# A change to a kernel

A Trainium2 kernel in raw Bass. Each change is traced through the code before it is run; then its result is given, and at the end why.

## The inputs

From the reference program:

~~~python
D_MODEL = 1024
BATCH = 1
SEQ = 256
DEPTH = 2
N_A_LAYERS = DEPTH // 2
N_B_LAYERS = DEPTH - N_A_LAYERS
D_FF = 2816
EPS = 1e-6
NEG = -1e30
M_HEADS = 8
M_DV = D_MODEL // M_HEADS
M_DQK = M_DV // 2
M_CHUNK = 64
N_QH = 16
N_KVH = 4
HEAD_DIM = 64
CMP_BLOCK = 32
CMP_STRIDE = 16
CMP_HIDDEN = 256
SEL_BLOCK = 64
SEL_TOPK = 16
WINDOW = 512
Q_BLOCK = 64
FORCE_SCORE = 1e4
N_MIXERS = 4
BLOCK_Q = 128
LN_EPS = 1e-5
RMS_EPS = 1e-6
DN_ALPHA = (2 * DEPTH) ** 0.25
DN_BETA = (8 * DEPTH) ** -0.25
ROPE_THETA = 500000.0
ROPE_FRACTION = 4
FOX_HEADS = 8
FOX_HEAD_DIM = D_MODEL // FOX_HEADS
DSA_HEADS = 8
DSA_HEAD_DIM = D_MODEL // DSA_HEADS
DSA_ROPE_DIM = DSA_HEAD_DIM // ROPE_FRACTION
DSA_NOPE_DIM = DSA_HEAD_DIM - DSA_ROPE_DIM
DSA_KV_RANK = 128
IDX_HEADS = 8
IDX_DIM = 64
IDX_ROPE_DIM = IDX_DIM // ROPE_FRACTION
TOPK_MAX = 256
RWKV_HEAD_DIM = 64
RWKV_HEADS = D_MODEL // RWKV_HEAD_DIM
RWKV_DECAY_LORA = 64
RWKV_AAA_LORA = 64
RWKV_GN_EPS = 64e-5
RET_HEADS = 4
def setup_inputs(seed=0):
    out = dict(first_inputs(seed))
    for name, value in second_inputs(seed + 1).items():
        if name != "x":
            out[name + "_2"] = value
    return out
def setup_inputs(seed=0):
    import zlib
    import numpy as np
    out = dict(_drawn_inputs(seed))
    spreads = {}
    factors = {'ffn_norm': 2.954,
     'a_g_head': 5.048,
     'kv_norm': 8.0,
     'cmp_pe': 8.0,
     'k_norm': 8.0,
     'b_q_norm': 8.0,
     'dsa_kv_norm_g_2': 8.0}
    for name, (base, spread) in spreads.items():
        noise = np.random.default_rng([zlib.crc32(name.encode()), seed]).standard_normal(out[name].shape)
        drawn = base * np.exp(spread * noise) if base else spread * noise
        out[name] = jnp.asarray(drawn.astype(out[name].dtype))
    for name, factor in factors.items():
        out[name] = (out[name] * factor).astype(out[name].dtype)
    return out
~~~

## The kernel

This version passes the check below. Parts that the changes do not touch are left out, as marked.

~~~python
from contextlib import ExitStack
import numpy as np
import concourse.bass as bass
from concourse import mybir
F32 = mybir.dt.float32
F32R = mybir.dt.float32r
U32 = mybir.dt.uint32
I32 = mybir.dt.int32
ALU = mybir.AluOpType
ACT = mybir.ActivationFunctionType
AX = mybir.AxisListType.X
P = 128
D = 1024
T = 256
KT = D // P
# ... lines 16 to 26 left out
HEADS = 8
# ... lines 28 to 67 left out
        return [(rows(w, 0, KT, c0, n), KT * n)]
    return [(rows(w, 4 * a, 4, c0, n), 4 * n) for a in range(2)]
def out_pieces(w):
    return [(rows(w, 2 * a, 2, 0, D), 2 * D) for a in range(4)]
def program(nc, a, out):
    A_CHUNK, B_CHUNK = "A", "B"
    stages = {
        "mlstm": (a["a_w_in"][0], [(A_CHUNK, 2048, 16), (A_CHUNK, 2064, 512), (A_CHUNK, 2576, 512),
# ... lines 76 to 84 stand in the diff
    order = ["ffn0", "mlstm", "mlstm_out", "ffn1", "kv", "ffn2", "nsa", "nsa_out", "ffn3",
             "fox", "fox_out", "dsa", "dsa_out"]
    outs = {"mlstm_out": a["a_w_out"][0], "nsa_out": a["b_w_out"][0], "fox_out": a["fox_w_out_2"],
            "dsa_out": a["dsa_w_out_2"]}
    first_piece, first_chunk, pieces = {}, {}, []
    n_chunks = 0
    for name in order:
        first_piece[name] = len(pieces)
        first_chunk[name] = n_chunks
# ... lines 94 to 97 left out
        else:
            w, chunks = stages[name]
# ... lines 100 to 103 left out
    with ExitStack() as ctx:
# ... lines 105 to 149 left out
        arena = sb("arena", [P, AW])
# ... lines 151 to 213 left out
        f_qT, f_kT, f_v, f_gate, d_sel = carve(0, 2048, 2048, 2048, 2048, 384)
        f_qT = f_qT.rearrange("p (k t) -> p k t", k=KT)
        f_kT = f_kT.rearrange("p (k t) -> p k t", k=KT)
        f_v = f_v.rearrange("p (s d) -> p s d", s=NT)
        f_gate = f_gate.rearrange("p (k t) -> p k t", k=KT)
        f_cm = xs[:, :, :].rearrange("p t d -> p (t d)").rearrange("p (h s) -> p h s", h=HEADS)
        z_mix = scr[:, :].rearrange("p (k t) -> p k t", k=KT)
        f_f = n_cm[:, 0:16].rearrange("p (t c) -> p t c", t=NT)
# ... lines 222 to 264 left out
        chunk_act = sem("chunk_act")
        chunk_dve = sem("chunk_dve")
# ... lines 267 to 285 left out
        pv_done = sem("pv_done")
        z_raw = sem("z_raw")
# ... lines 288 to 304 left out
        turns = ["ffn0", "mlstm", "mlstm_out", "ffn1", "kv", "ffn2", "nsa", "ffn3", "fox", "dsa"]
# ... lines 306 to 308 left out
        comes_from = {"mlstm": "ffn0", "ffn1": "mlstm_out", "kv": "ffn1", "ffn2": "ffn1", "nsa": "ffn2",
                      "ffn3": "nsa_out", "fox": "ffn3", "dsa": "ln0"}
        then_turns = {"ffn0": "mlstm", "mlstm_out": "ffn1", "ffn1": "kv", "ffn2": "nsa", "nsa_out": "ffn3",
                      "ffn3": "fox"}
        whole_banks = ("fox", "dsa")
# ... lines 314 to 338 left out
        unit0 = {"nsa": 0, "fox": 16, "dsa": 20}
        units = {"nsa": [(t, g, b) for t in range(NT) for g in range(KVH) for b in range(2)],
                 "fox": [(t, g, 0) for t in range(NT) for g in range(2)],
                 "dsa": [(t, g, 0) for t in range(NT) for g in range(2)]}
        unit_t = [t for st in ("nsa", "fox", "dsa") for t, _, _ in units[st]]
        zstage = {"nsa": 0, "fox": 1, "dsa": 2}
# ... lines 345 to 351 left out
        def chunk_end(stage, c):
            return first_piece[stage] + sum(2 if n * KT > PIECE else 1 for _, _, n in stages[stage][1][:c + 1])
        def piece_end(stage):
            later = [p for p in first_piece.values() if p > first_piece[stage]]
            return min(later) if later else NP
# ... lines 357 to 361 left out
        def cmp_piece(kv):
            return first_piece["ffn2"] + in_piece(2, cmp_after[kv]) + 2
        def out_of(f, i):
            return 3 * i + 4 + inserted(f, i + 2) if i < NI - 1 else 3 * i + 2 + inserted(f, NI)
        def turn_bank(name, t, w):
            if name == "mlstm_out":
                return 4 + 2 * t + w
            return w if t and name != "dsa" else 6 + w
        q_bank = (0, 1, 4, 5)
# ... lines 371 to 377 stand in the diff
            return P * j if i < 2 else place(j, T)
        def place(j, w):
            return 512 * (j % 2) + w * (j // 2)
        index_parts = [(0, (0, 2, 4, 6)), (0, (1, 3, 5, 7)), (1, (0, 2)), (1, (4, 6)), (1, (1, 3)), (1, (5, 7))]
        def second_tiles(u):
            return sum(unit_t[:u + 1])
        O_ps = PS[:, 6:8, :].rearrange("p b (k t) -> p (b k) t", t=P)
# ... lines 385 to 387 left out
        def _(sp):
# ... lines 389 to 392 left out
            for name in order:
                p0 = first_piece[name]
                if not name.startswith("ffn"):
                    for p in range(p0, piece_end(name)):
# ... lines 397 to 444 left out
        def _(pool):
# ... lines 446 to 471 left out
            for i, name in enumerate(["fox_out", "dsa_out"]):
# ... lines 473 to 481 left out
        def _(pe):
# ... lines 483 to 497 left out
            def turn_h(name, t, w):
                if name == "ffn2" and t:
                    pe.wait_ge(chunk_act, first_chunk["kv"] + 3)
                    pe.wait_ge(chunk_dve, first_chunk["kv"] + 3)
# ... lines 502 to 546 left out
            def ffn(f, during=None):
                name = f"ffn{f}"
                p0, n0 = first_piece[name], f * NI
# ... lines 550 to 612 left out
                in_half(NI - 1, 0)
                in_half(NI - 1, 1)
                out_step(NI - 2, lambda: turn_g(NI - 1))
                out_step(NI - 1)
            def chunk(stage, c, then=None):
                kind, _, n = stages[stage][1][c]
                q = first_chunk[stage] + c
# ... lines 620 to 626 stand in the diff
                ps = [(end - 1, 8)] if whole else [(end - 2, 4), (end - 1, 4)]
                pe.wait_ge(lo_done, end)
                if c == 0:
                    banks = []
                    for w in range(2):
                        wh, wl = parts_n(end - 1, 8, n) if whole else parts_n(end - 2 + w, 4, n)
                        k0 = 4 * w if whole else 0
# ... lines 634 to 647 left out
                tiles = range(NT) if kind == A_CHUNK else range(n // P)
                for m in tiles:
                    for i, (p, kn) in enumerate(ps):
                        wh, wl = parts_n(p, kn, n)
                        if kind == A_CHUNK:
# ... lines 653 to 671 left out
            def out_part(name, t, i):
                p = first_piece[name] + i
# ... lines 674 to 687 left out
            def out_stage(name, between=None):
                for t in range(NT):
                    if name != "mlstm_out":
                        pe.wait_ge(z_ready, 2 * zstage[name[:3]] + t + 1)
                    for i in range(4):
                        out_part(name, t, i)
                        if t == 0 and i == 1 and between:
                            between()
                        if t == 1 and i == 2 and name in then_turns:
                            for w in range(2):
                                turn_h(then_turns[name], 0, w)
# ... lines 699 to 706 left out
            def attend(stage, scores, values, finish=None):
                todo, u0 = units[stage], unit0[stage]
                def score(i):
                    t, g, b = todo[i]
                    u, w = u0 + i, P * (todo[i][0] + 1)
                    if i >= 2:
                        pe.wait_ge(masked, 4 * (u - 1))
                    bank = PS[:, 2 * (u % 2):2 * (u % 2) + 2, :].rearrange("p b n -> p (b n)")
                    for j in range(4):
                        last = scores(bank[:, place(j, w):place(j, w) + w], t, g, b, j, w)
                    last.then_inc(s_ready, 1)
                def turn_p(i):
                    u, t = u0 + i, todo[i][0]
                    pe.wait_ge(scaled, 4 * (u + 1))
                    if u:
                        pe.wait_ge(pt_act, u)
                    if second_tiles(u - 1) and u:
                        pe.wait_ge(pt_dve, second_tiles(u - 1))
                    for s in range(t + 1):
                        for j in range(4):
                            last = tr(PS[:, 4 + s, j * P:j * P + P], t_S[:, u % 2, j, s * P:s * P + P], ident)
                    last.then_inc(pt_ps, 1)
                def value(i):
                    u, (t, g, b) = u0 + i, todo[i]
                    pe.wait_ge(pt_act, u + 1)
                    if t:
                        pe.wait_ge(pt_dve, second_tiles(u))
                    if i and todo[i - 1][0] != t:
                        if finish:
                            finish(0)
                        pe.wait_ge(z_ready, 2 * zstage[stage] + 1)
                    values(t, g, b, t_PT[:, u % 2, :, :, :]).then_inc(pv_done, 1)
                score(0)
                for i in range(len(todo)):
                    if i + 1 < len(todo):
                        score(i + 1)
                    if i:
                        value(i - 1)
                    turn_p(i)
                value(len(todo) - 1)
            def attend_four(stage, scores, values, fill, uv=None):
                u0, name = unit0[stage], f"{stage}_out"
                def score(i):
                    t, g = i // 2, i % 2
                    w = P * (t + 1)
                    if t:
                        pe.wait_ge(masked, 4 * (u0 + 2))
                        pe.wait_ge(chunk_dve, first_chunk[stage] + len(stages[stage][1]))
# ... lines 755 to 770 left out
                def value(i):
# ... lines 772 to 775 left out
                    values(t, g, 0, t_PT[:, u % 2, :, :, :]).then_inc(pv_done, 1)
# ... lines 777 to 803 left out
            def per_head_values(V):
                def values(t, g, b, PT):
                    for j in range(4):
                        for s in range(t + 1):
                            last = mm(O_ps[:, 4 * g + j, :], V(s, 4 * g + j), PT[:, s, j, :],
                                      start=s == 0, stop=s == t, skip_group_check=True)
                    return last
                return values
# ... lines 812 to 822 left out
            pe.wait_ge(chunk_act, first_chunk["mlstm"] + 1)
            pe.wait_ge(chunk_dve, first_chunk["mlstm"] + 1)
# ... lines 825 to 835 left out
            chunk("mlstm", 4)
# ... lines 837 to 845 left out
            chunk("mlstm", 5)
            for j in range(2, 4):
                rows_of_heads(f"m_M{j}", grow[3], j)
            chunk("mlstm", 6)
# ... lines 850 to 866 left out
            pe.wait_ge(chunk_act, first_chunk["mlstm"] + 7)
            pe.wait_ge(chunk_dve, first_chunk["mlstm"] + 7)
# ... lines 869 to 877 left out
            out_stage("mlstm_out")
            ffn(1)
            chunk("kv", 0)
            chunk("kv", 1)
            chunk("kv", 2, "ffn2")
# ... lines 883 to 945 left out
            for c in range(3):
                chunk("nsa", c)
# ... lines 948 to 974 left out
            def n_values(t, g, b, PT):
                if b == 0:
                    for jj in range(2):
                        mm(O_ps[:, 2 * g + jj, :], VB[:, g, jj, :], n_cpT[:, t, g, :], start=jj == 0, stop=False,
                           skip_group_check=True)
                for s in range(t + 1):
                    for par_ in range(2):
                        last = mm(O_ps[64 * par_:64 * par_ + 64, 2 * g:2 * g + 2, :],
                                  VTS[:, b, s, HD * g:HD * g + HD], PT[:, s, par_:4:2, :], start=False,
                                  stop=b == 1 and s == t, skip_group_check=True)
                return last
# ... lines 986 to 1020 stand in the diff
                for c in range(3):
                    n, end = stages["dsa"][1][c][2], chunk_end("dsa", c)
                    if t == 0:
                        pe.wait_ge(lo_done, end)
                    for i in range(2):
                        if t == 0 and c == 2 and i == 1:
                            for w in range(2):
# ... lines 1028 to 1053 left out
            chunk("dsa", 3)
# ... lines 1055 to 1076 left out
            chunk("dsa", 4)
            pe.wait_ge(q_norm, 2)
            pe.wait_ge(chunk_act, first_chunk["dsa"] + 4)
            pe.wait_ge(chunk_dve, first_chunk["dsa"] + 4)
# ... lines 1081 to 1103 left out
            def uv(t):
                pe.wait_ge(ol_ready, t + 1)
                for hh in range(HEADS):
                    last = mm(O_ps[:, hh, :], d_wuv[:, hh, :], d_ol[:, hh, :], start=True, stop=True,
                              skip_group_check=True)
                last.then_inc(uv_done, 1)
            attend_four("dsa", d_scores, per_head_values(lambda s, hh: d_ckr[:, s, 0:P]), lambda: chunk("dsa", 5), uv)
        @block.scalar
        def _(act):
# ... lines 1113 to 1119 left out
            def hi(p, n=PIECE):
                act.wait_ge(landed[p % SLOTS], 32 * (p // SLOTS + 1))
                A(whi[:, p % SLOTS, 0:n], raw[:, p % SLOTS, 0:n], ACT.Copy).then_inc(hi_done, 1)
            def split_to(p_end):
                for p in range(split[0], min(p_end, NP)):
                    hi(p, pieces[p][1] if pieces[p] else PIECE)
                split[0] = max(split[0], min(p_end, NP))
# ... lines 1127 to 1132 left out
            def x_hi(name, t):
                for w in range(2):
                    act.wait_ge(turned, 4 * turns.index(name) + 2 * t + w + 1)
                    if name in gains:
                        for k in range(4):
                            last = A(XH[:, 4 * w + k, t * P:t * P + P], PS[:, turn_bank(name, t, w), k * P:k * P + P], ACT.Identity,
                                     scale=par[:, gains[name] + 4 * w + k:gains[name] + 4 * w + k + 1])
                    else:
                        last = A(XH[:, 4 * w:4 * w + 4, t * P:t * P + P],
                                 PS[:, turn_bank(name, t, w), :].rearrange("p (k t) -> p k t", k=4), ACT.Copy)
                    last.then_inc(turned_hi, 1)
            def turn(name, out=None):
                if out:
                    split_to(piece_end(out) + AHEAD - 1)
# ... lines 1147 to 1149 left out
                if out:
                    split_to(piece_end(out) + AHEAD)
# ... lines 1152 to 1156 left out
            def ffn(f, during=None):
                p0, n0 = first_piece[f"ffn{f}"], f * NI
                def exps(t, i):
# ... lines 1160 to 1163 left out
                    A(ffe[:, t, :], PS[:, 4 + t, 0:FC], ACT.Sigmoid, scale=rn[:, t:t + 1]).then_inc(exp_done, 1)
                def g_hi(i):
                    act.wait_ge(g_turned, n0 + i + 1)
                    to = GHz if i == NI - 1 else GH
                    A(to[:, :, :].rearrange("p k t -> p (k t)"), PS[:, 6, :], ACT.Copy).then_inc(gh_done, 1)
# ... lines 1169 to 1186 left out
            def even_bank(stage, c):
                split_to(min(chunk_end(stage, c) + AHEAD, first_piece["dsa_out"] + (4 if c == 5 else 1))
                         if stage == "dsa" else chunk_end(stage, c) + AHEAD)
                act.wait_ge(chunk_ps, first_chunk[stage] + c + 1)
                return bank_of(stage, c, 0)
# ... lines 1192 to 1194 left out
            def two(x):
                return x.rearrange("p (m t) -> p m t", m=2)
            def attend(stage, finish):
                todo, u0 = units[stage], unit0[stage]
                def exps(i):
                    u, w = u0 + i, P * (todo[i][0] + 1)
                    for j in range(4):
                        c = 4 * u + j
                        act.wait_ge(masked, c + 1)
                        A(t_S[:, u % 2, j, 0:w], t_S[:, u % 2, j, 0:w], ACT.Exp, scale=-1.0, bias=nmin[:, c:c + 1],
                          accum_out=zsum[:, c:c + 1]).then_inc(expd, 1)
                exps(0)
                for i in range(len(todo)):
                    if i + 1 < len(todo):
                        exps(i + 1)
                    act.wait_ge(pt_ps, u0 + i + 1)
                    A(t_PT[:, (u0 + i) % 2, 0, :, :].rearrange("p j t -> p (j t)"), PS[:, 4, :], ACT.Copy)\
                        .then_inc(pt_act, 1)
                    if i and todo[i - 1][0] != todo[i][0]:
                        finish(0, u0 + i)
                finish(1, u0 + len(todo))
            def exps_four(stage, i):
                u, w = unit0[stage] + i, P * (i // 2 + 1)
                for j in range(4):
                    c = 4 * u + j
                    act.wait_ge(masked, c + 1)
                    A(t_S[:, u % 2, j, 0:w], t_S[:, u % 2, j, 0:w], ACT.Exp, scale=-1.0, bias=nmin[:, c:c + 1],
                      accum_out=zsum[:, c:c + 1]).then_inc(expd, 1)
            def first_of_pt(stage, i):
                u = unit0[stage] + i
                act.wait_ge(pt_ps, u + 1)
                A(t_PT[:, u % 2, 0, :, :].rearrange("p j t -> p (j t)"), PS[:, 4 + i if i < 2 else 4, :], ACT.Copy)\
                    .then_inc(pt_act, 1)
            def z_parts(stage):
                def finish(t, _):
                    act.wait_ge(z_raw, 2 * (zstage[stage] - 1) + t + 1)
                    A(XH[:, :, t * P:t * P + P], z_mix, ACT.Copy).then_inc(z_hi, 1)
                return finish
# ... lines 1233 to 1239 left out
            split_to(1)
            x_hi("ffn0", 1)
            split_to(2)
# ... lines 1243 to 1249 left out
            o = even_bank("mlstm", 0)
            A(m_g[:, 0, :], o[:, 0:16], ACT.Identity, scale=rn[:, 0:1]).then_inc(chunk_act, 1)
            for c in (1, 2):
                o = even_bank("mlstm", c)
                A(m_og[:, 0, 512 * (c - 1):512 * c], o, ACT.Identity, scale=rn[:, 0:1]).then_inc(chunk_act, 1)
# ... lines 1255 to 1257 left out
            def log_forget(n):
                act.wait_ge(for_act, for_act_no[f"abs{n}"])
                A(grow[2], grow[2], ACT.Sigmoid, scale=-1.0).then_inc(by_act, 1)
            log_forget(0)
            act.wait_ge(chunk_act, first_chunk["mlstm"] + 3)
            act.wait_ge(chunk_dve, first_chunk["mlstm"] + 3)
            A(m_og, m_og, ACT.Sigmoid).then_inc(by_act, 1)
            o = even_bank("mlstm", 3)
            A(m_v[:, 0, 0:4, 0:P], o.rearrange("p (h d) -> p h d", h=4), ACT.Identity, scale=r2[:, 0:1]).then_inc(chunk_act, 1)
            o = side("m_floor")
            A(m_floor, o[:, 0:16].rearrange("p (t h) -> p t h", t=NT), ACT.Exp, scale=-1.0).then_inc(side_act, 1)
            o = even_bank("mlstm", 4)
            A(m_v[:, 0, 4:8, 0:P], o.rearrange("p (h d) -> p h d", h=4), ACT.Identity, scale=r2[:, 0:1]).then_inc(chunk_act, 1)
            def decay(j):
                o = side(f"m_M{j}")
                act.wait_ge(side_dve, looks(side_no["m_a"], "dve"))
                for i in range(2):
                    hh = 2 * j + i
                    A(m_E[:, hh, 0:T], o[:, i * T:i * T + T], ACT.Sigmoid, scale=-1.0, bias=m_a[:, 0, hh:hh + 1])
                    last = A(m_E[:, hh, T:384], o[:, i * T + P:i * T + T], ACT.Sigmoid, scale=-1.0,
# ... lines 1278 to 1281 left out
            o = even_bank("mlstm", 5)
            A(m_qT[:, 0:2, :], two(o), ACT.Copy).then_inc(chunk_act, 1)
            decay(2)
            decay(3)
            o = even_bank("mlstm", 6)
            A(m_kT[:, 0:2, :], two(o), ACT.Copy).then_inc(chunk_act, 1)
# ... lines 1288 to 1301 left out
            o = even_bank("kv", 0)
            A(v_cd[:, 0, :, :, :], dup8(o), ACT.Identity, scale=rn[:, 0:1]).then_inc(chunk_act, 1)
            def kv_halves(c):
                o = even_bank("kv", c)
                A(v_k[:, c - 1, 0, :, :], o[:, 0:256].rearrange("p (h d) -> p h d", h=KVH), ACT.Identity, scale=rn[:, 0:1])
                A(VTS[:, c - 1, 0, :], o[:, 256:512], ACT.Identity, scale=rn[:, 0:1]).then_inc(chunk_act, 1)
            def shifted(name, c):
                o = side(name)
                A(v_ct[0:64, 2 * c:2 * c + 2, :], two(o)[0:64, :, :], ACT.Copy)
                A(v_ct[64:128, 2 * c:2 * c + 2, 0:T - 1], two(o)[64:128, :, 1:T], ACT.Copy).then_inc(side_act, 1)
# ... lines 1312 to 1314 left out
            def block_hi(kv):
# ... lines 1316 to 1320 left out
                A(FH[:, :, :, 0:NCMP], v_fs, ACT.Copy).then_inc(by_act, 1)
# ... lines 1322 to 1324 left out
            def compressing(i, t):
# ... lines 1326 to 1329 left out
                elif t == 0 and i in (2, 3):
                    c = 2 * (i - 2)
                    o, b = side(f"kt{c}"), i - 2
                    A(KTS[:, b, 0:2, :], two(o), ACT.Identity, scale=par[:, R_KN + 1 + b:R_KN + 2 + b]).then_inc(side_act, 1)
# ... lines 1334 to 1337 left out
                elif (i, t) == (5, 1):
                    o = side("c0T")
                    A(v_scT[:, :, :].rearrange("p k m -> p (k m)"), o[:, 0:256], ACT.Copy).then_inc(side_act, 1)
# ... lines 1341 to 1344 left out
                elif (i, t) == (8, 1):
                    o = side("c1T")
                    for k in range(2):
                        src = o[:, k * P:k * P + P].rearrange("p (g n) -> p g n", g=KVH)
                        last = A(v_rep[:, k, :, :, :], src.unsqueeze(2).to_broadcast([P, KVH, 4, 32]), ACT.Copy)
# ... lines 1350 to 1353 left out
            for c in (0, 1):
                o = even_bank("nsa", c)
                A(xs[:, 0, 512 * c:512 * c + 512], o, ACT.Identity, scale=rn[:, 0:1]).then_inc(chunk_act, 1)
            o = even_bank("nsa", 2)
            A(n_gt[:, 0, :], o[:, 0:48], ACT.Identity, scale=rn[:, 0:1]).then_inc(chunk_act, 1)
            act.wait_ge(chunk_act, first_chunk["nsa"] + 3)
            act.wait_ge(chunk_dve, first_chunk["nsa"] + 3)
            A(n_gt, n_gt, ACT.Sigmoid).then_inc(by_act, 1)
            for j in (0, 2):
                act.wait_ge(q_ps, j + 1)
                A(n_qT[:, 2 * j:2 * j + 2, :], two(PS[:, 4 + j, :]), ACT.Identity, scale=qgain[:, 0:1])\
                    .then_inc(qT_act, 1)
            act.wait_ge(cs_neg, 1)
            A(n_cs, n_cs, ACT.Exp, scale=-1.0).then_inc(cs_exp, 1)
            act.wait_ge(cs_ps, 3)
            A(n_cpT[:, 0, :, :].rearrange("p g q -> p (g q)"), PS[:, 4, :], ACT.Copy).then_inc(cs_exp, 1)
            def n_finish(t, u):
                act.wait_ge(pv_done, u)
                A(XH[:, :, t * P:t * P + P], O_ps, ACT.Copy).then_inc(z_hi, 1)
            attend("nsa", n_finish)
            turn("ffn3", "nsa_out")
# ... lines 1375 to 1402 stand in the diff
                    .then_inc(by_act, 1)
            first = first_piece["dsa"]
            split_to(first + 3)
            deviation("ln0", 0)
            x_hi("dsa", 0)
            split_to(first + 5)
            deviation("ln0", 1)
            split_to(first + 7)
            x_hi("dsa", 1)
            act.wait_ge(chunk_ps, first_chunk["dsa"] + 1)
            A(d_ckr[:, 0, 0:160], PS[:, dsa_bank(0, 0), 0:160], ACT.Copy)
            A(d_qi[:, 0, 0:212], PS[:, dsa_bank(0, 0), 160:372], ACT.Copy).then_inc(chunk_act, 1)
            act.wait_ge(chunk_ps, first_chunk["dsa"] + 2)
            A(d_qi[:, 0, 212:512], PS[:, dsa_bank(1, 0), 0:300], ACT.Copy)
            A(d_kiwi[:, 0, 0:72], PS[:, dsa_bank(1, 0), 300:372], ACT.Copy).then_inc(chunk_act, 1)
            act.wait_ge(chunk_ps, first_chunk["dsa"] + 3)
            A(xs[:, 0, 0:512], PS[:, dsa_bank(2, 0), :], ACT.Copy).then_inc(chunk_act, 1)
            split_to(first + 8)
            o = side("wuk0")
            A(d_wukT[:, 0:4, :].rearrange("p h c -> p (h c)"), o, ACT.Copy).then_inc(side_act, 1)
            split_to(first + 9)
            o = side("qi0")
            A(d_qiT[:, 0:2, :], two(o), ACT.Copy).then_inc(side_act, 1)
            o = even_bank("dsa", 3)
            A(xs[:, 0, 512:1024], o, ACT.Copy).then_inc(chunk_act, 1)
            o = side("ki_ckv")
            A(d_kiT, o[:, 0:T], ACT.Copy)
            A(d_ckvT, o[:, T:2 * T], ACT.Identity, scale=par[:, R_CKV:R_CKV + 1]).then_inc(side_act, 1)
            def index_relu(i):
# ... lines 1432 to 1434 left out
                A(S_idx[:, i % 2, :], o, ACT.Relu, scale=0.125).then_inc(side_act, 1)
            for i in range(4):
                index_relu(i)
            split_to(first + 13)
            silu_sigmoid("dsa", 4, 0)
            for j in (0, 2):
                act.wait_ge(q_ps, 4 + j + 1)
                A(d_qT[:, 2 * j:2 * j + 2, :], two(PS[:, q_bank[j], :]), ACT.Copy, scale=-float(P) ** -0.5)\
# ... lines 1443 to 1445 left out
            for j in (0, 2):
                o = side(f"ql{j}")
                A(d_ql[:, 2 * j:2 * j + 2, :], two(o), ACT.Copy).then_inc(side_act, 1)
            exps_four("dsa", 0)
            exps_four("dsa", 1)
            silu_sigmoid("dsa", 5, 4)
            first_of_pt("dsa", 0)
            first_of_pt("dsa", 1)
            dsa_parts = z_parts("dsa")
            def latent_out(t):
                act.wait_ge(pv_done, unit0["dsa"] + 2 * t + 2)
                A(d_ol, O_ps, ACT.Identity, scale=par[:, R_CKV:R_CKV + 1]).then_inc(ol_ready, 1)
            latent_out(0)
            exps_four("dsa", 2)
            dsa_parts(0, 0)
            exps_four("dsa", 3)
            first_of_pt("dsa", 2)
            first_of_pt("dsa", 3)
# ... lines 1464 to 1468 left out
        def _(dve):
# ... lines 1470 to 1480 left out
            def split_to(p_end):
                for p in range(split[0], min(p_end, NP)):
                    lo(p, pieces[p][1] if pieces[p] else PIECE)
                split[0] = max(split[0], min(p_end, NP))
            def root(name, w, to=rr):
# ... lines 1486 to 1489 left out
                link(V.tensor_scalar(y.bitcast(I32), y.bitcast(I32), -1.0, float(0x5F3759DF), ALU.mult, ALU.add))
# ... lines 1491 to 1521 left out
            def two(x):
                return x.rearrange("p (m t) -> p m t", m=2)
            def sums_done(stage, name, t, w):
                if t == 1 and w == 1:
                    dve.wait_ge(used, piece_end(stage))
                else:
                    dve.wait_ge(acc_done, 3 * updates[name] + 2 * t + w + 1)
            def update(name, scale, t, w):
                sums_done(name, name, t, w)
                part = h[:, t, 512 * w:512 * w + 512]
                V.scalar_tensor_tensor(out=part, in0=acc_ps[:, t, w, :], scalar=scale, in1=part,
                                       op0=ALU.mult, op1=ALU.add).then_inc(h_part, 1)
            def update_and_turn(name, scale):
                then = then_turns[name]
                for t in range(NT):
                    for w in range(2):
                        update(name, scale, t, w)
# ... lines 1539 to 1548 left out
            def ffn(f, during=None):
                p0, n0 = first_piece[f"ffn{f}"], f * NI
# ... lines 1551 to 1587 left out
            def odd_bank(stage, c):
                split_to(chunk_end(stage, c) + AHEAD)
                dve.wait_ge(used, chunk_end(stage, c))
                return bank_of(stage, c, 1)
# ... lines 1592 to 1594 left out
            def attend(stage, masks, finish, gate=None):
                todo, u0 = units[stage], unit0[stage]
                def mask(i):
                    (t, g, b), u = todo[i], u0 + i
                    w = P * (t + 1)
                    dve.wait_ge(s_ready, u + 1)
                    if u >= 2:
                        dve.wait_ge(pt_ps, u - 1)
                    bank = PS[:, 2 * (u % 2):2 * (u % 2) + 2, :].rearrange("p b n -> p (b n)")
                    for j in range(4):
                        V.tensor_tensor_reduce(t_S[:, u % 2, j, 0:w], bank[:, place(j, w):place(j, w) + w], masks(t, g, j), 1.0, BIG * 4,
                                               ALU.add, ALU.min, nmin[:, 4 * u + j:4 * u + j + 1]).then_inc(masked, 1)
                def scale(i):
                    (t, g, b), u = todo[i], u0 + i
                    w = P * (t + 1)
                    r = rz[:, 4 * u:4 * u + 4]
                    dve.wait_ge(expd, 4 * u + 4)
                    link(V.reciprocal(r, zsum[:, 4 * u:4 * u + 4]))
                    if gate:
                        link(V.tensor_tensor(r, r, gate(t, g, b), ALU.mult))
                    for j in range(4):
                        V.tensor_scalar(t_S[:, u % 2, j, 0:w], t_S[:, u % 2, j, 0:w], rz[:, 4 * u + j:4 * u + j + 1],
                                        None, ALU.mult).then_inc(scaled, 1)
                mask(0)
                for i in range(len(todo)):
                    if i + 1 < len(todo):
                        mask(i + 1)
                    scale(i)
                    if todo[i][0]:
                        dve.wait_ge(pt_ps, u0 + i + 1)
                        V.tensor_copy(t_PT[:, (u0 + i) % 2, 1, :, :].rearrange("p j t -> p (j t)"), PS[:, 5, :])\
                            .then_inc(pt_dve, 1)
                    if i and todo[i - 1][0] != todo[i][0]:
                        finish(0, u0 + i)
                finish(1, u0 + len(todo))
            def mask_four(stage, i, mask):
                u, w = unit0[stage] + i, P * (i // 2 + 1)
                dve.wait_ge(s_ready, u + 1)
                dve.wait_ge(pt_ps, u - 1)
                for j in range(4):
                    at = score_at(i, j)
                    V.tensor_tensor_reduce(t_S[:, u % 2, j, 0:w], score_bank(i)[:, at:at + w], mask(i // 2, i % 2, j),
                                           1.0, BIG * 4, ALU.add, ALU.min, nmin[:, 4 * u + j:4 * u + j + 1])\
                        .then_inc(masked, 1)
            def scale_four(stage, i):
                u, w = unit0[stage] + i, P * (i // 2 + 1)
                dve.wait_ge(expd, 4 * u + 4)
                link(V.reciprocal(rz[:, 4 * u:4 * u + 4], zsum[:, 4 * u:4 * u + 4]))
                for j in range(4):
                    V.tensor_scalar(t_S[:, u % 2, j, 0:w], t_S[:, u % 2, j, 0:w], rz[:, 4 * u + j:4 * u + j + 1],
                                    None, ALU.mult).then_inc(scaled, 1)
            def second_of_pt(stage, i):
                u = unit0[stage] + i
                dve.wait_ge(pt_ps, u + 1)
                V.tensor_copy(t_PT[:, u % 2, 1, :, :].rearrange("p j t -> p (j t)"), PS[:, 5, :]).then_inc(pt_dve, 1)
            def low_of_z(stage, t, z):
                dve.wait_ge(z_hi, 2 * zstage[stage] + t + 1)
                V.tensor_tensor(XL[:, :, t * P:t * P + P], z, XH[:, :, t * P:t * P + P].bitcast(F32), ALU.subtract)\
                    .then_inc(z_ready, 1)
# ... lines 1654 to 1696 left out
            V.tensor_scalar(m_g[:, 1, :], o[:, 0:16], rn[:, 1:2], None, ALU.mult).then_inc(chunk_dve, 1)
            for c in (1, 2):
                o = odd_bank("mlstm", c)
                V.tensor_scalar(m_og[:, 1, 512 * (c - 1):512 * c], o, rn[:, 1:2], None, ALU.mult).then_inc(chunk_dve, 1)
# ... lines 1701 to 1729 left out
            V.tensor_scalar(m_v[:, 1, 0:4, 0:P], o.rearrange("p (h d) -> p h d", h=4), r2[:, 1:2], None, ALU.mult).then_inc(chunk_dve, 1)
# ... lines 1731 to 1733 left out
            V.tensor_scalar(m_v[:, 1, 4:8, 0:P], o.rearrange("p (h d) -> p h d", h=4), r2[:, 1:2], None, ALU.mult).then_inc(chunk_dve, 1)
# ... lines 1735 to 1745 left out
            V.tensor_copy(m_qT[:, 2:4, :], two(o)).then_inc(chunk_dve, 1)
            decay(2)
            o = odd_bank("mlstm", 6)
            V.tensor_copy(m_kT[:, 2:4, :], two(o)).then_inc(chunk_dve, 1)
# ... lines 1750 to 1791 left out
            V.tensor_scalar(v_cd[:, 1, :, :, :], dup8(o), rn[:, 1:2], None, ALU.mult).then_inc(chunk_dve, 1)
            def kv_halves(c):
                o = odd_bank("kv", c)
                V.tensor_scalar(v_k[:, c - 1, 1, :, :], o[:, 0:256].rearrange("p (h d) -> p h d", h=KVH), rn[:, 1:2], None, ALU.mult)
                V.tensor_scalar(VTS[:, c - 1, 1, :], o[:, 256:512], rn[:, 1:2], None, ALU.mult).then_inc(chunk_dve, 1)
            def shifted(name, c):
                o = side(name)
                V.tensor_copy(v_ct[0:64, 2 * c:2 * c + 2, :], two(o)[0:64, :, :])
                V.tensor_copy(v_ct[64:128, 2 * c:2 * c + 2, 0:T - 1], two(o)[64:128, :, 1:T]).then_inc(side_dve, 1)
            kv_halves(1)
            split_to(chunk_end("kv", 2) + AHEAD)
# ... lines 1803 to 1840 left out
            def key_half(c):
                o, b = side(f"kt{c}"), c // 2
                V.tensor_scalar(KTS[:, b, 2:4, :], two(o), par[:, R_KN + 1 + b:R_KN + 2 + b], None, ALU.mult)\
                    .then_inc(side_dve, 1)
            def compressing(i, t):
                if (i, t) == (0, 0):
                    dve.wait_ge(chunk_dve, first_chunk["kv"] + 3)
                    dve.wait_ge(chunk_act, first_chunk["kv"] + 3)
# ... lines 1849 to 1901 left out
            for c in (0, 1):
                o = odd_bank("nsa", c)
                V.tensor_scalar(xs[:, 1, 512 * c:512 * c + 512], o, rn[:, 1:2], None, ALU.mult).then_inc(chunk_dve, 1)
            dve.wait_ge(chunk_act, first_chunk["nsa"] + 2)
            dve.wait_ge(chunk_dve, first_chunk["nsa"] + 2)
# ... lines 1907 to 1910 left out
            o = odd_bank("nsa", 2)
            V.tensor_scalar(n_gt[:, 1, :], o[:, 0:48], rn[:, 1:2], None, ALU.mult).then_inc(chunk_dve, 1)
# ... lines 1913 to 1917 left out
            for j in (1, 3):
                dve.wait_ge(q_ps, j + 1)
                V.tensor_scalar(n_qT[:, 2 * j:2 * j + 2, :], two(PS[:, 4 + j, :]), qgain[:, 0:1], None, ALU.mult)\
# ... lines 1921 to 1942 left out
            dve.wait_ge(cs_ps, 4)
            V.tensor_copy(n_cpT[:, 1, :, :].rearrange("p g q -> p (g q)"), PS[:, 5, :]).then_inc(cs_neg, 1)
            def n_finish(t, u):
                low_of_z("nsa", t, O_ps)
            attend("nsa", lambda t, g, j: caus[:, P * (1 - t):2 * P], n_finish,
                   lambda t, g, b: n_gt[:, t, QH * (b + 1) + 4 * g:QH * (b + 1) + 4 * g + 4])
            split_to(piece_end("nsa_out") + AHEAD - 1)
# ... lines 1950 to 1956 stand in the diff
                dve.wait_ge(chunk_act, first_chunk[stage] + c + 1)
                g = f_gate[:, m:m + 4, :]
# ... lines 1959 to 1994 stand in the diff
            for w in range(2):
                x_lo("dsa", 0, w)
            split_to(first + 5)
            layer_norm("fox", 0, 1)
            split_to(first + 6)
            for w in range(2):
                x_lo("dsa", 1, w)
            split_to(first + 7)
            dve.wait_ge(used, chunk_end("dsa", 0))
            V.tensor_copy(d_ckr[:, 1, 0:160], PS[:, dsa_bank(0, 1), 0:160])
            V.tensor_copy(d_qi[:, 1, 0:212], PS[:, dsa_bank(0, 1), 160:372]).then_inc(chunk_dve, 1)
            dve.wait_ge(used, chunk_end("dsa", 1))
            V.tensor_copy(d_qi[:, 1, 212:512], PS[:, dsa_bank(1, 1), 0:300])
            V.tensor_copy(d_kiwi[:, 1, 0:72], PS[:, dsa_bank(1, 1), 300:372]).then_inc(chunk_dve, 1)
            o = side("wuk1")
            V.tensor_copy(d_wukT[:, 4:8, :].rearrange("p h c -> p (h c)"), o).then_inc(side_dve, 1)
            dve.wait_ge(chunk_act, first_chunk["dsa"] + 2)
            dve.wait_ge(chunk_dve, first_chunk["dsa"] + 2)
# ... lines 2013 to 2032 left out
            split_to(first + 8)
            dve.wait_ge(used, chunk_end("dsa", 2))
            V.tensor_copy(xs[:, 1, 0:512], PS[:, dsa_bank(2, 1), :]).then_inc(chunk_dve, 1)
            o = side("qi1")
            V.tensor_copy(d_qiT[:, 2:4, :], two(o)).then_inc(side_dve, 1)
# ... lines 2038 to 2051 left out
            split_to(first + 10)
            dve.wait_ge(used, chunk_end("dsa", 3))
            V.tensor_copy(xs[:, 1, 512:1024], bank_of("dsa", 3, 1)).then_inc(chunk_dve, 1)
# ... lines 2055 to 2082 left out
            dve.wait_ge(chunk_act, first_chunk["dsa"] + 4)
            dve.wait_ge(chunk_dve, first_chunk["dsa"] + 4)
# ... lines 2085 to 2090 left out
            split_to(first + 11)
            for j in (1, 3):
                dve.wait_ge(q_ps, 4 + j + 1)
                V.tensor_scalar(d_qT[:, 2 * j:2 * j + 2, :], two(PS[:, q_bank[j], :]), -float(P) ** -0.5, None, ALU.mult)\
# ... lines 2095 to 2097 left out
            for j in (1, 3):
                o = side(f"ql{j}")
                V.tensor_copy(d_ql[:, 2 * j:2 * j + 2, :], two(o)).then_inc(side_dve, 1)
            silu_gate("dsa", 4, 0)
            def d_mask(t, g, j):
                return d_sel[:, 0:P] if t == 0 else d_sel[:, P:384]
            mask_four("dsa", 0, d_mask)
            mask_four("dsa", 1, d_mask)
            split_to(first + 12)
            scale_four("dsa", 0)
            scale_four("dsa", 1)
            choose(1)
# ... lines 2110 to 2117 stand in the diff
            mask_four("dsa", 3, d_mask)
            low_of_z("dsa", 0, z_mix)
            scale_four("dsa", 2)
            scale_four("dsa", 3)
            split_to(first + 15)
            second_of_pt("dsa", 2)
            second_of_pt("dsa", 3)
            split_to(NP)
            dve.wait_ge(uv_done, 2)
            raw_z("dsa", 1)
            low_of_z("dsa", 1, z_mix)
            for t in range(NT):
                layer_norm("dsa", 1, t)
_INS = ["x", "ffn_norm", "ffn_w_in", "ffn_w_out", "mix_norm", "a_w_in", "a_b_if", "a_g_head", "a_w_out", "kv_norm",
        "kv_w", "cmp_pe", "cmp_w1", "cmp_w2", "k_norm", "b_w_in", "b_q_norm", "b_w_out", "ln_g_2", "ln_b_2",
        "fox_w_in_2", "fox_b_f_2", "fox_w_out_2", "dsa_w_in_2", "dsa_kv_norm_g_2", "dsa_w_uk_2", "dsa_w_uv_2",
# ... lines 2134 to 2151 left out
~~~

## The check

Each version is built for the chip and then run in the instruction-level simulator with its race detector on. The run must end, and the outputs must be finite and agree with the reference within bounds. A version can fail by a data race, a semaphore race, a deadlock, NaN or inf, wrong values, a read of memory that it has not written, or a refusal by the build. The simulator fills memory that was never written with NaN and refuses most reads of bytes that still belong to an earlier tile. The race detector takes semaphore waits and drains, with what follows from them, as order. Queue order serves between TensorE's matmuls and transposes, except in the row-tile case below; on another engine it does not order a compute instruction's write after an earlier compute instruction's read, whatever the distance. It also counts as data races, when nothing orders them, two engines on one PSUM bank and 32-partition quadrant, reads included; two matmuls from different row tiles of one tiling mode into one bank and quadrant; and two Pool instructions in which different Q7 cores both read or both write the same 16 partitions, the cores being counted from each operand's start partition. A wait on an engine's compute instruction covers its earlier compute instructions. Most reads of SBUF or PSUM bytes last written under another tensor's name are refused, padding included.

## Change 1, to the kernel above

~~~diff
--- before.py
+++ after.py
@@ -76,9 +76,9 @@
                                    (A_CHUNK, 1024, 512), (A_CHUNK, 1536, 512), (B_CHUNK, 0, 512), (B_CHUNK, 512, 512)]),
         "kv": (a["kv_w"], [(A_CHUNK, 0, 512), (A_CHUNK, 512, 512), (A_CHUNK, 1024, 512)]),
         "nsa": (a["b_w_in"][0], [(A_CHUNK, 0, 512), (A_CHUNK, 512, 512), (A_CHUNK, 1024, 48)]),
-        "fox": (a["fox_w_in_2"], [(A_CHUNK, 3072, 8), (B_CHUNK, 3080, 512), (B_CHUNK, 3592, 512),
-                                  (A_CHUNK, 2048, 512), (A_CHUNK, 2560, 512), (B_CHUNK, 0, 512), (B_CHUNK, 512, 512),
-                                  (B_CHUNK, 1024, 512), (B_CHUNK, 1536, 512)]),
+        "fox": (a["fox_w_in_2"], [(A_CHUNK, 2736, 344), (A_CHUNK, 2048, 344), (A_CHUNK, 2392, 344), (B_CHUNK, 3080, 512),
+                                  (B_CHUNK, 0, 512), (B_CHUNK, 512, 512), (B_CHUNK, 1024, 512), (B_CHUNK, 1536, 512),
+                                  (B_CHUNK, 3592, 512)]),
         "dsa": (a["dsa_w_in_2"], [(A_CHUNK, 1024, 372), (A_CHUNK, 1396, 372), (A_CHUNK, 0, 512),
                                   (A_CHUNK, 512, 512), (B_CHUNK, 1768, 512), (B_CHUNK, 2280, 512)]),
     }
@@ -371,7 +371,7 @@
         def dsa_bank(c, t):
             return (4, 5, 0)[c] if t == 0 else c + 1
         def chunk_bank(stage, c):
-            return 2 if (stage, c) == ("dsa", 5) else 4 - 2 * (c % 3)
+            return 2 if (stage, c) in (("fox", 8), ("dsa", 5)) else 4 - 2 * (c % 3)
         def score_bank(i):
             return PS[:, i, :] if i < 2 else PS[:, 2 * i - 4:2 * i - 2, :].rearrange("p b n -> p (b n)")
         def score_at(i, j):
@@ -620,7 +620,10 @@
                 b0 = chunk_bank(stage, c)
                 end = chunk_end(stage, c)
                 if c >= 3:
-                    evicted = q - (5, 5, 5, 1, 1, 0)[c] if stage == "dsa" else q - 2
+                    if (stage, c) == ("fox", 8):
+                        pe.wait_ge(chunk_act, q)
+                        pe.wait_ge(chunk_dve, q)
+                    evicted = q - (1 if c < 5 else 0) if stage == "dsa" else q - 2
                     pe.wait_ge(chunk_act, evicted)
                     pe.wait_ge(chunk_dve, evicted)
                 whole = n * KT <= PIECE
@@ -986,35 +989,34 @@
             attend("nsa", n_scores, n_values)
             out_stage("nsa_out")
             ffn(3)
-            for c in range(3):
-                chunk("fox", c)
+            chunk("fox", 0)
+            chunk("fox", 1)
             pe.wait_ge(chunk_act, first_chunk["fox"] + 1)
             pe.wait_ge(chunk_dve, first_chunk["fox"] + 1)
             o = side("f_rows")
             for t in range(NT):
                 last = tr(o[0:HEADS, t * P:t * P + P], f_f[:, t, :], ident)
             last.then_inc(side_ps, 1)
+            chunk("fox", 2)
             chunk("fox", 3)
-            chunk("fox", 4)
             pe.wait_ge(side_src, src_no["f_cum"])
             rows_of_heads("f_C0", grow[3], 0)
             rows_of_heads("f_C1", grow[3], 1)
-            chunk("fox", 5)
+            chunk("fox", 4)
             rows_of_heads("f_C2", grow[3], 2)
             rows_of_heads("f_C3", grow[3], 3)
-            for c in range(6, 9):
+            for c in range(5, 8):
                 chunk("fox", c)
-            pe.wait_ge(chunk_act, first_chunk["fox"] + 9)
-            pe.wait_ge(chunk_dve, first_chunk["fox"] + 9)
+            pe.wait_ge(chunk_act, first_chunk["fox"] + 8)
+            pe.wait_ge(chunk_dve, first_chunk["fox"] + 8)
             def f_scores(o, t, g, b, j, w):
                 last = mm(o, f_qT[:, 4 * g + j, t * P:t * P + P], f_kT[:, 4 * g + j, 0:w], start=True, stop=t == 1,
                           skip_group_check=True)
                 if t == 0:
                     last = mm(o, ident, caus[:, P:2 * P], start=False, stop=True, skip_group_check=True)
                 return last
-            attend("fox", f_scores,
-                   per_head_values(lambda s, hh: f_v[:, s, hh * P:hh * P + P]))
-            out_stage("fox_out")
+            attend_four("fox", f_scores, per_head_values(lambda s, hh: f_v[:, s, hh * P:hh * P + P]),
+                        lambda: chunk("fox", 8))
             for w in range(2):
                 turn_h("dsa", 0, w)
             for t in range(NT):
@@ -1375,28 +1377,42 @@
             ffn(3)
             turn("fox")
             o = even_bank("fox", 0)
-            A(f_f[:, 0, :], o[:, 0:8], ACT.Copy).then_inc(chunk_act, 1)
+            A(f_f[:, 0, :], o[:, 336:344], ACT.Copy)
+            A(f_v[:, 0, 688:1024], o[:, 0:336], ACT.Copy).then_inc(chunk_act, 1)
+            o = even_bank("fox", 1)
+            A(f_v[:, 0, 0:344], o[:, 0:344], ACT.Copy).then_inc(chunk_act, 1)
             def silu_sigmoid(stage, c, m):
                 o = even_bank(stage, c)
                 A(f_gate[:, m:m + 2, :], two(o), ACT.Sigmoid)
                 act.wait_ge(used, chunk_end(stage, c))
                 A(f_gate[:, m + 2:m + 4, :], two(bank_of(stage, c, 1)), ACT.Sigmoid).then_inc(chunk_act, 1)
-            silu_sigmoid("fox", 1, 0)
-            silu_sigmoid("fox", 2, 4)
             o = side("f_rows")
             A(grow[1], o[0:HEADS, 0:T], ACT.Identity, bias=bif[:, 2:3]).then_inc(side_act, 1)
             log_forget(1)
-            for c in (3, 4):
+            o = even_bank("fox", 2)
+            A(f_v[:, 0, 344:688], o[:, 0:344], ACT.Copy).then_inc(chunk_act, 1)
+            silu_sigmoid("fox", 3, 0)
+            for c in (4, 5):
                 o = even_bank("fox", c)
-                A(f_v[:, 0, 512 * (c - 3):512 * (c - 3) + 512], o, ACT.Copy).then_inc(chunk_act, 1)
-            for c in (5, 6):
+                A(f_qT[:, 4 * (c - 4):4 * (c - 4) + 2, :], two(o), ACT.Copy, scale=-float(P) ** -0.5)\
+                    .then_inc(chunk_act, 1)
+            for c in (6, 7):
                 o = even_bank("fox", c)
-                A(f_qT[:, 4 * (c - 5):4 * (c - 5) + 2, :], two(o), ACT.Copy, scale=-float(P) ** -0.5)\
-                    .then_inc(chunk_act, 1)
-            for c in (7, 8):
-                o = even_bank("fox", c)
-                A(f_kT[:, 4 * (c - 7):4 * (c - 7) + 2, :], two(o), ACT.Copy).then_inc(chunk_act, 1)
-            attend("fox", z_parts("fox"))
+                A(f_kT[:, 4 * (c - 6):4 * (c - 6) + 2, :], two(o), ACT.Copy).then_inc(chunk_act, 1)
+            split_to(first_piece["fox_out"] + 3)
+            exps_four("fox", 0)
+            exps_four("fox", 1)
+            silu_sigmoid("fox", 8, 4)
+            first_of_pt("fox", 0)
+            first_of_pt("fox", 1)
+            fox_parts = z_parts("fox")
+            fox_parts(0, 0)
+            exps_four("fox", 2)
+            exps_four("fox", 3)
+            split_to(piece_end("fox_out"))
+            first_of_pt("fox", 2)
+            first_of_pt("fox", 3)
+            fox_parts(1, 0)
             def deviation(name, t):
                 act.wait_ge(for_act, for_act_no[f"{name}{t}"])
                 A(scr[:, :], h[:, t, :], ACT.Square, bias=lns[:, 4 + t:5 + t], accum_out=ss[:, t:t + 1])\
@@ -1950,7 +1966,10 @@
             update_and_turn("nsa_out", 1.0)
             ffn(3)
             o = odd_bank("fox", 0)
-            V.tensor_copy(f_f[:, 1, :], o[:, 0:8]).then_inc(chunk_dve, 1)
+            V.tensor_copy(f_f[:, 1, :], o[:, 336:344])
+            V.tensor_copy(f_v[:, 1, 688:1024], o[:, 0:336]).then_inc(chunk_dve, 1)
+            o = odd_bank("fox", 1)
+            V.tensor_copy(f_v[:, 1, 0:344], o[:, 0:344]).then_inc(chunk_dve, 1)
             def silu_gate(stage, c, m):
                 if stage == "fox":
                     split_to(chunk_end(stage, c) + AHEAD)
@@ -1959,36 +1978,51 @@
                 b0 = chunk_bank(stage, c)
                 V.tensor_tensor(g, g, PS[:, b0:b0 + 2, :].rearrange("p b (m t) -> p (b m) t", m=2), ALU.mult)\
                     .then_inc(chunk_dve, 1)
-            silu_gate("fox", 1, 0)
-            silu_gate("fox", 2, 4)
             log_forget(1, "f_rows")
             V.tensor_copy(grow[3], grow[2]).then_inc(side_src, 1)
-            for c in (3, 4):
-                o = odd_bank("fox", c)
-                V.tensor_copy(f_v[:, 1, 512 * (c - 3):512 * (c - 3) + 512], o).then_inc(chunk_dve, 1)
+            o = odd_bank("fox", 2)
+            V.tensor_copy(f_v[:, 1, 344:688], o[:, 0:344]).then_inc(chunk_dve, 1)
+            silu_gate("fox", 3, 0)
             def gate_sums(j):
                 o = two(side(f"f_C{j}"))
                 V.tensor_tensor(f_cm[:, 2 * j:2 * j + 2, :], o, caus.unsqueeze(1).to_broadcast([P, 2, T]), ALU.add)\
                     .then_inc(side_dve, 1)
             gate_sums(0)
             gate_sums(1)
-            for c in (5, 6):
+            for c in (4, 5):
                 o = odd_bank("fox", c)
-                V.tensor_scalar(f_qT[:, 4 * (c - 5) + 2:4 * (c - 5) + 4, :], two(o), -float(P) ** -0.5, None, ALU.mult)\
+                V.tensor_scalar(f_qT[:, 4 * (c - 4) + 2:4 * (c - 4) + 4, :], two(o), -float(P) ** -0.5, None, ALU.mult)\
                     .then_inc(chunk_dve, 1)
-                if c == 5:
+                if c == 4:
                     gate_sums(2)
                     gate_sums(3)
-            for c in (7, 8):
+            for c in (6, 7):
                 o = odd_bank("fox", c)
-                V.tensor_copy(f_kT[:, 4 * (c - 7) + 2:4 * (c - 7) + 4, :], two(o)).then_inc(chunk_dve, 1)
-            def gated_z(stage, t):
+                V.tensor_copy(f_kT[:, 4 * (c - 6) + 2:4 * (c - 6) + 4, :], two(o)).then_inc(chunk_dve, 1)
+            split_to(first_piece["fox_out"] + 3)
+            def raw_z(stage, t):
+                dve.wait_ge(chunk_dve, first_chunk[stage] + len(stages[stage][1]))
                 V.tensor_tensor(z_mix, O_ps, f_gate[:, :, t * P:t * P + P], ALU.mult).then_inc(z_raw, 1)
-                low_of_z(stage, t, z_mix)
-            def f_finish(t, u):
-                dve.wait_ge(pv_done, u)
-                gated_z("fox", t)
-            attend("fox", lambda t, g, j: f_cm[:, 4 * g + j, 0:P * (t + 1)], f_finish)
+            def f_mask(t, g, j):
+                return f_cm[:, 4 * g + j, 0:P * (t + 1)]
+            mask_four("fox", 0, f_mask)
+            mask_four("fox", 1, f_mask)
+            scale_four("fox", 0)
+            scale_four("fox", 1)
+            silu_gate("fox", 8, 4)
+            dve.wait_ge(pv_done, unit0["fox"] + 2)
+            raw_z("fox", 0)
+            mask_four("fox", 2, f_mask)
+            low_of_z("fox", 0, z_mix)
+            mask_four("fox", 3, f_mask)
+            scale_four("fox", 2)
+            scale_four("fox", 3)
+            split_to(piece_end("fox_out"))
+            second_of_pt("fox", 2)
+            second_of_pt("fox", 3)
+            dve.wait_ge(pv_done, unit0["fox"] + 4)
+            raw_z("fox", 1)
+            low_of_z("fox", 1, z_mix)
             first = first_piece["dsa"]
             split_to(first + 3)
             layer_norm("fox", 0, 0)
@@ -2110,8 +2144,6 @@
             silu_gate("dsa", 5, 4)
             split_to(first + 13)
             mask_four("dsa", 2, d_mask)
-            def raw_z(stage, t):
-                V.tensor_tensor(z_mix, O_ps, f_gate[:, :, t * P:t * P + P], ALU.mult).then_inc(z_raw, 1)
             dve.wait_ge(uv_done, 1)
             raw_z("dsa", 0)
             split_to(first + 14)
~~~

### Trace

1. The diff, hunk by hunk.
 - Stage table: fox becomes three A chunks of 344 columns, then five B chunks, then a B chunk at 3592. There are still nine.
 - `chunk_bank`: ("fox", 8) goes to banks 2-3.
 - `chunk`: fox 8 waits for counts of `q` on `chunk_act` and `chunk_dve`. The dsa tuple becomes an expression.
 - PE: `side("f_rows")` comes after chunk 1, and `f_C0` to `f_C3` fall around chunk 4. The score wait is +8. `attend_four` with `chunk("fox", 8)` as fill replaces `attend` and `out_stage`.
 - ACT: new eviction order, then `exps_four`, `first_of_pt` and `z_parts`.
 - DVE: the matching evictions, then the `mask_four` sequence. `raw_z` moves up and gains a `chunk_dve` wait, and `gated_z` goes.

2. Columns. Chunk 0 covers 2736..3079. `o[:, 0:336]` is 2736..3071, which is v columns 688..1023, and `o[:, 336:344]` is 3072..3079, the forget gates. Chunk 1 from 2048 is v 0..343, and chunk 2 from 2392 is v 344..687. Together 344+344+336 = 1024, so v is covered once. Gates are 3080 -> m=0 and 3592 -> m=4. q takes c=4,5 with offset 4(c-4), k takes c=6,7 with 4(c-6). All of `f_qT`, `f_kT`, `f_v` and `f_gate` is written. 344 fp32 is 1376 bytes, inside one bank.

3. Is 344 a legal piece width? `whole = n * KT <= PIECE` compares 2752. PIECE is not printed, but both branches exist: `parts_n(end - 1, 8, n)` and `parts_n(end - 2 + w, 4, n)`, each taking n, and `chunk_end` counts pieces by the same comparison. The c == 0 body is left out in part; its printed operands depend on n only.

4. Banks. `4 - 2 * (c % 3)` gives, for c=0..7: 4, 2, 0, 4, 2, 0, 4, 2; fox 8 gets 2. For c=3..7 the wait is q-2 = first+c-2, so chunk c-3 has been evicted; chunk 3 needs first+1, chunk 7 needs first+5 (chunk 4). Chunk 8 replaces chunk 7 in banks 2-3. Would q-2 be too weak there? Yes alone, but `pe.wait_ge(chunk_act, q)` and its dve twin need first+8, which includes chunk 7. The dsa expression yields 1, 1, 0 for c=3, 4, 5, the same as the old tuple.

5. Counts. ACT increments `chunk_act` for 0, 1, 2, silu 3, 4, 5, 6, 7, silu 8, in that order: nine. DVE does the same on `chunk_dve`. The uncounted `f_f` copies precede the counted `f_v` copy on the same engine, so PE's wait for first+1 covers them before `f_rows`.

6. Does the reordered middle part deadlock? PE: 0, 1, f_rows, 2, 3, C0, C1, 4, C2, C3, 5, 6, 7. ACT: 0, 1, f_rows, log_forget, 2, silu 3, 4... DVE: 0, 1, log_forget, 2, gate 3, C0, C1, 4, C2, C3, 5... PE reaches chunk 2 without DVE's chunk 2, since chunks below 3 have no eviction wait. DVE publishes the cumulative sum before waiting for chunk 2. Chunk 5 needs first+3, which DVE gives before C0. Each `odd_bank` splits weights before it waits, so `lo_done` for the next chunk is not held. No cycle.

7. Weight supply for the late chunk 8. PE needs `lo_done` at `chunk_end("fox", 8)` while DVE is occupied with masks. Both engines run `split_to(first_piece["fox_out"] + 3)` after chunk 7, so chunk 8's two pieces are split first. Could that exceed the slots? SLOTS and AHEAD are left out. The request is five pieces past chunk 7's end; the ordinary `even_bank` asks for its chunk's two pieces plus AHEAD before that chunk has run. The dsa cap at chunk 4, `dsa_out + 1`, is already chunk 4's end plus three, five past chunk 3's end. Similar depth, so no printed shortage.

8. Scores. Units 16, 17 use banks 0 and 1; chunk 5 (banks 0-1) was evicted under first+8. Four heads of 128 fill one bank. Each head's start matmul and its causal add finish before the next head starts, so clearing the bank's bits harms no open sum. Unit 18 uses banks 0-1 after `masked` 72, that is units 16 and 17. Unit 19 uses banks 2-3 after `chunk_dve` first+9; gate 8 had waited on ACT's silu 8, so both readers are done.

9. `f_cm` is written by DVE and read by DVE. Is a wait between them? `gate_sums(3)` precedes chunk 5's increment; PE waits for +8 before score 0, and `mask_four` waits for `s_ready` 17. Ordered. `t_S`: unit 16 waits for `pt_ps` 15, unit 17 for 16, unit 18 for 17, each two units back.

10. XH and XL are still chunk 8's operands during attention. `fox_parts(0, 0)` overwrites XH after `z_raw` 1; DVE raises it after gate 8, which waits for ACT's silu 8, and that waits for `used` at chunk 8's end. XL is written after `z_hi` 3. Closed.

11. `raw_z("fox", 0)`: `pv_done` 18 covers both t=0 values; the new wait for first+9 covers DVE's own `f_gate` writes. For dsa the length is 6 and six DVE increments precede it, so the moved function does not hang. Its definition now precedes both uses.

12. Would value(2) overwrite O_ps before raw_z(0) read it? The value body is partly left out. Still, value(2) waits on PT, which needs unit 18 scaled, hence `masked` from `mask_four("fox", 2)`, issued on DVE after raw_z(0); a wait covers earlier instructions. Ordered without the unseen line.

13. z_mix reuse: DVE reads it in `low_of_z("fox", 0, ...)` and writes it in raw_z(1). Queue order is not enough. `mask_four("fox", 3)` follows the read, ACT's exps wait for that mask, and `scale_four("fox", 3)` waits for `expd`. ACT's own read is closed by `z_hi` 3.

14. Late waits. ACT: first_of_pt 0 and 1, fox_parts(0), exps 2. raw_z(0) precedes mask 2 on DVE, so no cycle. `pt_ps`, `pt_act`, `pt_dve`, `z_raw` (1, 2, then 3, 4 for dsa) and `z_hi` keep their totals. Output parts inside `attend_four`, their `acc_done` increments and the `uv=None` branch are left out; `name = f"{stage}_out"` shows they follow the stage, and all four fox_out pieces are requested split before `second_of_pt`.

15. Weighing. No fault follows from the printed lines. The riskiest new access is chunk 8 running beside attention with XH, XL and banks 2-3 shared; the `q` waits, score's `chunk_dve` wait and the `used` -> `chunk_act` -> `z_raw` chain close it. What remains is in the unprinted `attend_four` body without `uv`. Forecast: it should pass; failing that, a data race there would be likeliest.

Verdict before the run: it passes the check (chance of passing: 79 in 100).

### Result

The version passed the check.

## Why change 1 passed

A near version failed with a data race:

~~~text
RaceCondition: Single-core race (core 0)
READ(arena) without proper synchronization with prior op WRITE(arena) which is DVE instruction #1170, but this READ is only synchronized with DVE instructions through #1168.
Prior Instruction I-11433 : DVE TensorTensor wait:S[chunk_act]>=22 out=[dt.float32@arena_set+7168:[[12672, 128], [1, 1024]]] in=[dt.float32@arena_set+7168:[[12672, 128], [1, 1024]], dt.float32@PS_set+1024:[[4096, 128], [1, 1024]]] op=AluOpType.mult  update:S[chunk_dve]++1
[cut]
~~~

From that version to this one:

~~~diff
--- before.py
+++ after.py
@@ -1410,4 +1410,5 @@
             exps_four("fox", 2)
             exps_four("fox", 3)
+            split_to(piece_end("fox_out"))
             first_of_pt("fox", 2)
             first_of_pt("fox", 3)
@@ -2001,4 +2002,5 @@
             split_to(first_piece["fox_out"] + 3)
             def raw_z(stage, t):
+                dve.wait_ge(chunk_dve, first_chunk[stage] + len(stages[stage][1]))
                 V.tensor_tensor(z_mix, O_ps, f_gate[:, :, t * P:t * P + P], ALU.mult).then_inc(z_raw, 1)
             def f_mask(t, g, j):
@@ -2016,4 +2018,5 @@
             scale_four("fox", 2)
             scale_four("fox", 3)
+            split_to(piece_end("fox_out"))
             second_of_pt("fox", 2)
             second_of_pt("fox", 3)
~~~

The easiest place to break was `raw_z("fox", 0)`. It reads all eight head blocks of `f_gate`, and `silu_gate("fox", 8, 4)` on the same engine has just written the last four. `dve.wait_ge(pv_done, unit0["fox"] + 2)` orders PE's values, not that multiply.

The line that holds is `dve.wait_ge(chunk_dve, first_chunk[stage] + len(stages[stage][1]))`. For fox it is 13 + 9 = 22, which the gate's own increment reaches.

In the near version, which lacked this line, the message names the write: a DVE multiply at `arena_set+7168`, that is 6144 for `f_gate` plus 4 × 256, with `PS_set+1024`, bank 2, as its other operand, raising `chunk_dve`. It is chunk 8's gate. The reader is cut off; likely it is `raw_z("fox", 0)`, ordered only through #1168 while the write is #1170.

The rule comes from the message, and the Trainium skill's VectorE page agrees: the DRAIN does not make a same-engine read-after-write safe. In the kernel before the change, both gates came before PE's `chunk_dve` wait of +9, and `pv_done` lay behind that wait.

On a chip. No chip run of this version is shown, and a pass in the simulator leaves that open.

The trace in hindsight. Step 11 decided it: "the new wait for first+9 covers DVE's own `f_gate` writes" is the line that the near version lacked, though step 15 ranked the sharing of XH, XL and banks 2-3 as riskier.

Step 7's comparison at "is already chunk 4's end plus three" holds, though not by the cap alone. That value stands inside a `min` with `chunk_end(stage, c) + AHEAD`, so there it is only an upper limit, and AHEAD is not printed; but ACT's `split_to(first + 13)` just before `silu_sigmoid("dsa", 4, 0)` reaches at least that far, since chunks 0 to 4 have at most ten pieces.

Step 7 (slots), step 3 (PIECE) and step 14 (the `attend_four` body, placed from `name` alone) rested on left-out lines. The pass settles those doubts for the simulator.

To carry over. When a late producer is moved next to its consumer on the same VectorE queue, check that the consumer stands behind a wait that covers the producer (on its own semaphore or on a later compute instruction's), or behind an explicit drain. A wait on another engine's work does not cover it unless that engine, before issuing that work, had itself passed a wait that covers the producer.
